# A change to a kernel

A Trainium2 kernel in raw Bass. Each change is traced through the code before it is run; then its result is given, and at the end why.

## The inputs

From the reference program:

~~~python
D_MODEL = 1024
BATCH = 1
SEQ = 256
DEPTH = 2
A_HEADS = 16
A_KV_HEADS = 4
A_HEAD_DIM = 64
A_REP = A_HEADS // A_KV_HEADS
IDX_HEADS = 8
IDX_DIM = 64
IDX_TOPK_MAX = 256
Q_BLOCK = 128
A_Q = A_HEADS * A_HEAD_DIM
A_KV = A_KV_HEADS * A_HEAD_DIM
A_IN = A_Q + 2 * A_KV + IDX_HEADS * IDX_DIM + IDX_DIM + IDX_HEADS
A_SPLITS = (A_Q, A_Q + A_KV, A_Q + 2 * A_KV, A_Q + 2 * A_KV + IDX_HEADS * IDX_DIM,
            A_Q + 2 * A_KV + IDX_HEADS * IDX_DIM + IDX_DIM)
B_HEADS = 4
B_DK = D_MODEL // 2 // B_HEADS
B_DV = D_MODEL // B_HEADS
B_GATE_RANK = 16
B_GATE_TAU = 16.0
B_CHUNK = 64
B_QK = B_HEADS * B_DK
B_V = B_HEADS * B_DV
B_IN = 2 * B_QK + 2 * B_V + B_GATE_RANK
B_SPLITS = (B_QK, 2 * B_QK, 2 * B_QK + B_V, 2 * B_QK + 2 * B_V)
D_FF = 4 * D_MODEL
ROPE_THETA = 500000.0
ROT_DIM = A_HEAD_DIM // 4
LN_EPS = 1e-5
RMS_EPS = 1e-6
DN_ALPHA = (2 * DEPTH) ** 0.25
DN_BETA = (8 * DEPTH) ** -0.25
N_A_LAYERS = (DEPTH + 1) // 2
N_B_LAYERS = DEPTH // 2
DEPTH_2 = 1
def setup_inputs(seed=0):
    out = dict(first_inputs(seed))
    for name, value in second_inputs(seed + 1).items():
        if name != "x":
            out[name + "_2"] = value
    return out
def setup_inputs(seed=0):
    import zlib
    import numpy as np
    out = dict(_drawn_inputs(seed))
    spreads = {}
    factors = {'b_b_a': 4.426,
     'b_g_norm': 8.0,
     'b_fgt_2': 32.856,
     'lam_q1_2': 4.431,
     'lam_k1_2': 3.186,
     'lam_k2_2': 2.822,
     'diff_norm_2': 2.768,
     'b_glu_2': 7.302,
     'conv_dw_b_2': 3.971,
     'conv_ln_g_2': 2.797,
     'conv_ln_b_2': 8.0,
     'b_gate_2': 8.0,
     'ffn_dw_b_2': 3.892}
    for name, (base, spread) in spreads.items():
        noise = np.random.default_rng([zlib.crc32(name.encode()), seed]).standard_normal(out[name].shape)
        drawn = base * np.exp(spread * noise) if base else spread * noise
        out[name] = __import__('jax').numpy.asarray(drawn.astype(out[name].dtype))
    for name, factor in factors.items():
        out[name] = (out[name] * factor).astype(out[name].dtype)
    return out
~~~

## The kernel

This version passes the check below. Parts that the changes do not touch are left out, as marked.

~~~python
import numpy as np
import concourse.bass as bass
from concourse import mybir
from concourse.alu_op_type import AluOpType as ALU
from contextlib import ExitStack
P = 128
S = 256
D = 1024
DB = D // P
RING = 4
UT = 16
UW = UT * P
AHEAD = 3
# ... lines 14 to 20 left out
FB = 22
# ... lines 22 to 51 left out
COUNT.update(xv0=1, xv1=1)
U0, PLACE = {}, []
for _name, _n, _at in USE:
    U0[_name] = len(PLACE)
# ... lines 56 to 59 left out
def plan():
    job, last, n = {}, {}, [0]
    def add(name, i=0, unit=None, banks=1):
        job[name, i] = n[0]
        n[0] += banks
        if unit:
            last[U0[unit] + i] = n[0] - 1
    def units(name, count, banks=1):
        for i in range(count):
            add(name, i, name, banks)
    def norm(name, mean=False):
        if mean:
            add(name + "_mean")
        add(name + "_sq"); add(name + "_rstd")
# ... lines 74 to 110 left out
    norm("pre_mix")
    units("aq", 2); add("fg")
    for name in ("ak", "av", "fq", "fk", "fv", "c", "s"):
# ... lines 114 to 122 stand in the diff
    units("fu", FB)
    for i in range(DB):
# ... lines 125 to 129 left out
JOB, LAST = plan()
# ... lines 131 to 169 left out
def build(nc, units_d, x_d, mem_d, pos_d, vec_d, const_d, narrow_a_d, narrow_b_d, narrow_f_d, w_a2_d, b_fgt_d, lam_d, out_d):
# ... lines 171 to 174 left out
    with ctx:
        def sem(name):
            return ctx.enter_context(nc.semaphore(name))
        def sbuf(name, shape, dt=f32, where=ctx):
            return where.enter_context(nc.sbuf_tensor(name, shape, dt))
# ... lines 180 to 185 left out
        xh = sbuf("xh", [P, DB, S], f32r)
# ... lines 187 to 200 left out
        ident, ones = const("ident"), const("ones", 0, P)
        lg = [sbuf(f"lg{i}", [P, 2, S]) for i in range(2)]
        pr = [sbuf(f"pr{i}", [P, 2, S]) for i in range(2)]
        pT = [sbuf(f"pT{i}", [P, 4, P]) for i in range(2)]
# ... lines 205 to 207 left out
        squares_of = pr + lg
# ... lines 209 to 243 left out
        mtmp = [mtmp0, mtmp1]
        _, mlo0, _, mhi1, mlo1, mhi0 = stage(
# ... lines 246 to 252 stand in the diff
            ("gh", [P, FB, S], f32r), ("gl", [P, FB, S], f32r), ("fpad0", [P, 2, 2 + S]), ("fpad1", [P, 2, 2 + S]),
            ("fconv", [P, 2, 2, S]), ("fth", [P, 2, S]), ("fy", [P, 2, S]))
        fpad = [fpad0, fpad1]
        lin = [ctx.enter_context(nc.psum_tensor(f"lin{i}", [P, 2, S], f32)) for i in range(RING)]
        att = [ctx.enter_context(nc.psum_tensor(f"att{i}", [P, 512], f32)) for i in range(4)]
# ... lines 258 to 261 left out
        job_done = sem("job_done")
# ... lines 263 to 267 left out
        split_hi, split_lo = sem("split_hi"), sem("split_lo")
# ... lines 269 to 271 left out
        lg_ready, neg_ready, exp_done, p_ready = sem("lg_ready"), sem("neg_ready"), sem("exp_done"), sem("p_ready")
        pT_psum, pT_sb, pv_psum, o_done = sem("pT_psum"), sem("pT_sb"), sem("pv_psum"), sem("o_done")
# ... lines 274 to 276 left out
        z_summed, centered, squared, normed = sem("z_summed"), sem("centered"), sem("squared"), sem("normed")
        shifted, near_squared, near_added, shift_squared = sem("shifted"), sem("near_squared"), sem("near_added"), sem("shift_squared")
        paired, scaled, inv_ready = sem("paired"), sem("scaled"), sem("inv_ready")
# ... lines 280 to 287 left out
        ya_squared, b_y, b_hi, b_lo = sem("ya_squared"), sem("b_y"), sem("b_hi"), sem("b_lo")
        mixed, conv_done, conv_normed, conv_tanh = sem("mixed"), sem("conv_done"), sem("conv_normed"), sem("conv_tanh")
        ff_tap, ff_conv, ff_tanh, ff_y, ff_hi, ff_lo = sem("ff_tap"), sem("ff_conv"), sem("ff_tanh"), sem("ff_y"), sem("ff_hi"), sem("ff_lo")
        dve_step, act_step = sem("dve_step"), sem("act_step")
        def counts(events):
            n, out = 0, {}
            for name, k in events:
                out[name] = n
                n += k
            return out
        SPLIT = counts([(e, 4) for e in ("x", "ao", "mlp0", "gla", "go", "mlp1", "mix", "mem", "out", "xq")] + [("xo", 2), ("ffn", 4)])
        NORMED = counts([("ln0", 4), ("ln1", 4), ("ln2", 4), ("ln3", 4), ("post_mix", 4), ("post_x", 4), ("post_ffn", 4)])
        SCALED = counts([(e, 3) for e in ("ln0", "ln1", "ln2", "ln3", "pre_mix", "mem", "post_mix", "pre_x", "post_x", "pre_ffn", "post_ffn")])
# ... lines 301 to 309 stand in the diff
        NEAR = counts([("ln0", 5), ("ln1", 6), ("ln2", 5), ("ln3", 6)])
        ADDED = {ln: 5 * i for ln, i in LN.items()}
# ... lines 312 to 320 left out
        def evacuated(eng, j, g=None):
            eng.wait_ge(evac[j % RING], per(j // RING + 1, g, 1))
        def filled(eng, j, g=None):
            eng.wait_ge(job_done, per(j + 1, g, RING))
# ... lines 325 to 327 left out
            def link(self, ins):
                ins.then_inc(self.sem, 1)
                self.n += 1
                self.eng.wait_ge(self.sem, per(self.n, self.g, self.step))
# ... lines 332 to 340 left out
        UNITS_ATT = [("D", j, t) for j in range(4) for t in range(2)] \
            + [("F", i, None) for i in range(8)] + [("X", j, None) for j in range(4)]
        ATT0 = {k: [u[0] for u in UNITS_ATT].index(k) for k in "DFX"}
# ... lines 344 to 346 left out
        def att_blocks(u):
            return [(m, b) for m in range(1 if UNITS_ATT[u][0] == "D" else 2) for b in range(att_keys(u, m) // P)]
# ... lines 349 to 351 left out
        def att_out(u):
            k, i, t = UNITS_ATT[u]
            return {"D": aqT, "F": fqT, "X": xqT}[k][:, i // 2 if k == "F" else i, att_cols(u)]
        def att_scores(u, m):
            bank, at = (m, 0) if UNITS_ATT[u][0] == "D" else (u % 2, S * m)
# ... lines 357 to 362 stand in the diff
            def load(u):
                if u - RING in DMA_LOWS:
# ... lines 365 to 380 left out
            for c in range(4):
                sp.wait_ge(normed, NORMED["post_ffn"] + c + 1)
# ... lines 383 to 404 left out
        def _(pe):
            mm = nc.tensor.matmul
            def bank(j, g=None):
                if j >= RING:
                    evacuated(pe, j - RING, g)
                return lin[j % RING]
# ... lines 411 to 418 left out
            def unit_up(u, j, g=None):
                arrived(u, g)
                o = bank(j, g)
                for m in range(2):
                    for k in range(DB):
                        last = three(o[:, m, :], tile(u, m * DB + k), (xh[:, k, :], xl[:, k, :]), k == 0, k == DB - 1)
                last.then_inc(job_done, 1)
# ... lines 426 to 475 left out
            def unit_tok(u, j):
                arrived(u)
                o = bank(j)
                for t in range(2):
                    for k in range(DB):
                        at = slice(t * P, (t + 1) * P)
# ... lines 482 to 485 left out
            def mem_quarter(name, i, q):
                u, o = U0[name] + i, lin[JOB[name, i] % RING]
                if q == 0:
                    arrived(u)
                    bank(JOB[name, i])
                n = q // 2
                for k in range(4 * (q % 2), 4 * (q % 2) + 4):
                    if name == "xk":
                        last = three(o[:, n, :], tile(u, n * DB + k), mem_part(k), k == 0, k == DB - 1)
                    else:
                        last = three(o[:, n, :], mem_part(k, slice(n * P, n * P + P)), tile(u, 2 * k, 2), k == 0, k == DB - 1)
                if q == 3:
                    last.then_inc(job_done, 1)
            def unit_wide(u, j, a):
                arrived(u)
                for b in range(2):
# ... lines 502 to 505 left out
                    last.then_inc(job_done, 1)
            def ups(name, event=None):
                for i in range(COUNT[name]):
                    if event and i == 0:
                        unit_first(U0[name], JOB[name, 0], event)
                    else:
                        unit_up(U0[name] + i, JOB[name, i])
            def have(event, n=4):
                pe.wait_ge(split_lo, SPLIT[event] + n)
            def keep_warm(n):
                for _ in range(n):
                    mm(att[0][:, 0:P], ident, ident, start=True, stop=True)
            def token_sum(o, col, block, first, last, width=P):
                flat = o[:].rearrange("p a s -> p (a s)")
                for t in range(2):
# ... lines 521 to 540 stand in the diff
                for n in range(heads):
                    for t in range(2):
# ... lines 543 to 551 stand in the diff
            def layer_norm(name):
                keep_warm(5)
                pe.wait_ge(z_summed, SUMMED[name] + DB)
                mm(bank(JOB[name + "_mean", 0])[:, 0, :], ones, zsum[:], start=True, stop=True).then_inc(job_done, 1)
# ... lines 556 to 563 left out
                last.then_inc(job_done, 1)
# ... lines 565 to 594 left out
            def forget_values(u):
                pe.wait_ge(pT_sb, u + 2)
                pe.wait_ge(o_done, u)
# ... lines 598 to 603 left out
                last.then_inc(pv_psum, 2)
            def att_transpose(u):
                pe.wait_ge(p_ready, u + 1)
                if u:
                    pe.wait_ge(pT_sb, u)
                for n, (m, b) in enumerate(att_blocks(u)):
                    last = nc.tensor.transpose(att[2][:, n * P:(n + 1) * P], pr[u % 2][:, m, b * P:(b + 1) * P], ident)
                last.then_inc(pT_psum, 1)
            def att_values(u):
                k, i, t = UNITS_ATT[u]
                pe.wait_ge(pT_sb, u + 1)
                if u:
                    pe.wait_ge(o_done, u)
                for n, (m, b) in enumerate(att_blocks(u)):
# ... lines 618 to 623 stand in the diff
            def att_step(s, u0, n):
                if s < n:
# ... lines 626 to 764 left out
            def level(l):
# ... lines 766 to 768 left out
                for hd in range(4):
                    for c in range(4):
                        at = slice(c * 64, c * 64 + 64)
# ... lines 772 to 802 left out
            def in_chunks():
                pe.wait_ge(attn_acc, 6)
                for i in range(2):
                    for n in range(2):
                        hd = 2 * i + n
                        for dv in range(2):
                            at = slice(hd * S + dv * P, hd * S + dv * P + P)
# ... lines 810 to 818 left out
            for i in range(4):
                if i == 3:
                    pe.wait_ge(kd_ready, 1)
                    for t in range(2):
# ... lines 823 to 825 left out
                        last.then_inc(job_done, 1)
# ... lines 827 to 843 left out
            last.then_inc(job_done, 1)
            keep_warm(3)
            for i in range(2):
                spread("gla", i, 2)
            keep_warm(9)
# ... lines 849 to 855 stand in the diff
            for k in range(DB):
                last = mm(o[0:8, 0, :], narrow_f[:, k, :], z[:, k, :], start=k == 0, stop=k == DB - 1)
            last.then_inc(job_done, 1)
# ... lines 859 to 876 left out
            for i in range(1, 4):
                unit_up(U0["gate0"] + i, JOB["gate0", i])
                att_step(10 + i, ATT0["D"], 16)
                if i == 1:
# ... lines 881 to 884 left out
                    last.then_inc(job_done, 1)
# ... lines 886 to 888 left out
            def branch(n, b, i):
                if i == 0:
                    pe.wait_ge(b_lo, 2 * n + 2)
                unit_wide(U0[f"br{b}"] + i, JOB[f"br{b}", i], (bhi, blo))
# ... lines 893 to 900 left out
            for i in range(4):
                unit_up(U0["gate1"] + i, JOB["gate1", i])
                if i == 1:
                    o = bank(JOB["conv_mean", 0])
                    pe.wait_ge(conv_done, 1)
# ... lines 906 to 922 stand in the diff
                if i == 0:
# ... lines 924 to 944 stand in the diff
            arrived(u)
            o = bank(j)
            for m in range(2):
                for k in range(DB):
                    last = three(o[:, m, :], tile(u, m * DB + k), (xh[:, k, :], xl[:, k, :]), k == 0, k == DB - 1)
                if m == 0:
                    evacuated(pe, JOB["xk", 0])
                    evacuated(pe, JOB["xq", 0])
# ... lines 953 to 976 stand in the diff
            for c in range(2):
                have("xo", c + 1)
                for b in range(2):
                    for m in range(2):
                        for k in (2 * c, 2 * c + 1):
                            last = three(banks[b][:, m, :], tile(U0["xo"], (2 * b + m) * 4 + k), (xh[:, k, :], xl[:, k, :]), m == k == 0, m == 1 and k == 3)
# ... lines 983 to 990 stand in the diff
                for i in range(2, 2 + RING):
                    unit_up(U0["fu"] + i, JOB["fu", i], g)
            for n in range(DB * FB):
# ... lines 994 to 996 left out
                if k == 0:
                    o = bank(JOB["fd", i])
                if i == 0:
                    pe.wait_ge(ff_lo, k + 1)
# ... lines 1001 to 1009 stand in the diff
        @block.scalar
        def _(act):
            f = nc.scalar.activation
            chain = Chain(act, act_step)
            eps_ln, eps_rms, one = const("ln_eps"), const("rms_eps"), const("one")
            def two(t, c):
                return t[:, 2 * c:2 * c + 2, :]
            def high_part(u, g=None, used=None):
                if u >= NU:
                    return
                act.wait_ge(raw_full[u % RING], per(16 * (u // RING + 1), g, 16))
                if u >= RING:
                    act.wait_ge(job_done, per(LAST[u - RING] + 1 if used is None else used, g, RING))
                if u in DMA_LOWS:
                    f(wlo[u % RING][:], raw[u % RING][:], ACT.Copy, scale=-1.0).then_inc(negated, 1)
                f(whi[u % RING][:], raw[u % RING][:], ACT.Copy).then_inc(hi_ready, 1)
# ... lines 1026 to 1028 left out
            def passed(name):
                for i in range(COUNT[name]):
                    high_part(U0[name] + i + AHEAD)
# ... lines 1032 to 1035 left out
            def split(event, src, ready, n=4):
                for c in range(n):
                    ready(c)
                    f(two(xh, c), two(src, c), ACT.Copy).then_inc(split_hi, 1)
            def squares(name, src, ready, n=4, bias=None):
                for c in range(n):
                    ready(c)
                    if bias is None:
                        last = f(squares_of[c][:], two(src, c), ACT.Square)
                    else:
                        for m in range(2):
                            last = f(squares_of[c][:, m, :], src[:, 2 * c + m, :], ACT.Square, bias=bias(2 * c + m))
                    last.then_inc(squared, 1)
            def deviation(name, over, eps, n=2):
                width = P if n == 2 else 64
                j = JOB[name + "_sq", 0]
                filled(act, j)
                if INV[name]:
                    act.wait_ge(inv_ready, INV["conv"] if name == "mem" else INV[name])
                sums = lin[j % RING][:].rearrange("p a s -> p (a s)")[:, 0:n * width].rearrange("p (n w) -> p n w", w=width)[:, :, 0]
                at = 4 if name == "mem" else 0
                f(dev[:, at:at + n], sums, ACT.Sqrt, scale=1.0 / over, bias=eps).then_inc(evac[j % RING], 1)
            def load_sqrt():
                f(sqrt_ahead[:], const("one"), ACT.Sqrt)
            def is_scaled(name):
                return lambda c: act.wait_ge(scaled, SCALED[name] + c + 1) if c < 3 else evacuated(act, JOB[name + "_rstd", 0])
            def is_normed(name):
                return lambda c: act.wait_ge(normed, NORMED[name] + c + 1)
# ... lines 1064 to 1071 left out
            def layer_norm(name, event, bias):
# ... lines 1073 to 1076 left out
                if event:
                    for c in range(4):
# ... lines 1079 to 1081 left out
                        last.then_inc(split_hi, 1)
            def att_exp(u):
                act.wait_ge(neg_ready, u + 1)
                if u >= 2:
                    act.wait_ge(pT_psum, u - 1)
# ... lines 1087 to 1091 left out
            def att_transposed(u):
                act.wait_ge(pT_psum, u + 1)
                if u >= 2:
                    act.wait_ge(pv_psum, u - 1)
                n = len(att_blocks(u))
                f(pT[u % 2][:, 0:n, :], att[2][:, 0:n * P].rearrange("p (n q) -> p n q", q=P), ACT.Copy).then_inc(pT_sb, 1)
            def att_result(u):
                k, i, t = UNITS_ATT[u]
                if k == "F" and i % 2 == 0:
                    return
# ... lines 1102 to 1107 stand in the diff
                if s < n:
                    att_exp(u0 + s)
# ... lines 1110 to 1114 left out
            split("x", h, lambda c: act.wait_ge(x_loaded, 16))
# ... lines 1116 to 1118 left out
            f(iwT[64:72, :], lin[j % RING][64:72, 0, :], ACT.Copy).then_inc(iw_rows, 1)
# ... lines 1120 to 1336 left out
            for i in range(2):
                f(two(z, i), two(aqT, i), ACT.Square).then_inc(ya_squared, 1)
# ... lines 1339 to 1348 left out
            for i in range(4):
                if i < 2:
                    act.wait_ge(mixed, 2 * i + 2)
                gates(3, i)
                if i == 0:
                    branch_split(1, sgate, lambda c: act.wait_ge(b_y, c + 1))
                att_step(16 + i, ATT0["D"], 16)
                if i == 0:
                    act.wait_ge(b_lo, 2)
                    for n in range(2):
                        act.dma_start(mem_half[n][:], mem_d[:, 4 * n:4 * n + 4, :]).then_inc(mem_loaded, 16)
# ... lines 1360 to 1366 stand in the diff
                gates(1, i)
                if i == 0:
# ... lines 1369 to 1390 stand in the diff
            passed("br2")
            split("out", z, lambda c: act.wait_ge(mixed, 12 + c + 1))
            for i in range(4):
                unit("out", i)
                j = JOB["out", i]
                f(squares_of[i][:], lin[j % RING][:], ACT.Square).then_inc(squared, 1)
                f(two(z, i), lin[j % RING][:], ACT.Copy).then_inc(evac[j % RING], 1)
# ... lines 1398 to 1400 left out
            f(two(xkT, 0), lin[JOB["xk", 0] % RING][:], ACT.Copy).then_inc(evac[JOB["xk", 0] % RING], 1)
# ... lines 1402 to 1404 left out
            f(two(xkT, 1), lin[JOB["xk", 1] % RING][:], ACT.Copy).then_inc(evac[JOB["xk", 1] % RING], 1)
# ... lines 1406 to 1409 left out
            f(xv_tok[:, :, 0:S], lin[JOB["xv0", 0] % RING][:], ACT.Copy).then_inc(evac[JOB["xv0", 0] % RING], 1)
            copy("xq", 0, two(xqT, 0))
            high_part(U0["xq"] + 1 + AHEAD)
            att_exp(ATT0["X"])
# ... lines 1414 to 1445 stand in the diff
                    u = s
                    unit("fu", u)
# ... lines 1448 to 1450 left out
                    f(fpad[u % 2][:, :, 2:], lin[j % RING][:], ACT.Copy).then_inc(evac[j % RING], 1)
# ... lines 1452 to 1456 left out
                if 1 <= s < FB + 1:
                    u = s - 1
                    act.wait_ge(ff_conv, u + 1)
                    f(fth[:, u % 2, :], fconv[:, u % 2, 0, :], ACT.Tanh, scale=0.5).then_inc(ff_tanh, 1)
                if s >= 2:
                    u = s - 2
                    act.wait_ge(ff_y, u + 1)
                    f(gh[:, u, :], fy[:, u % 2, :], ACT.Copy).then_inc(ff_hi, 1)
            load_sqrt()
            high_part(U0["fd"] + AHEAD)
            for i in range(DB):
                j = JOB["fd", i]
                filled(act, j)
                for u in range(U0["fd"] + RING, NU):
# ... lines 1471 to 1477 stand in the diff
        @block.vector
        def _(dve):
# ... lines 1480 to 1482 left out
            def two(t, c):
                return t[:, 2 * c:2 * c + 2, :]
# ... lines 1485 to 1495 left out
            def next_low(name, i=None):
                for n in range(COUNT[name]) if i is None else (i,):
                    low_part(U0[name] + n + AHEAD)
            def low(event, src, c):
# ... lines 1500 to 1512 stand in the diff
                for c in range(n):
                    ins = v.scalar_tensor_tensor(out=two(t, c), in0=over(p[:, 0, :]), scalar=-1.0 / width, in1=two(t, c), op0=ALU.mult, op1=ALU.add)
# ... lines 1515 to 1521 left out
            def scale(name, c, src, dst, g_name, i=0, at=0):
                j = JOB[name + "_rstd", 0]
                p = psum(j)
                for m in (2 * c, 2 * c + 1):
                    ins = v.scalar_tensor_tensor(out=dst[:, m - at, :], in0=src[:, m - at, :], scalar=vcol(g_name, i + m), in1=p[:, 0, :], op0=ALU.mult, op1=ALU.mult)
                if c < 3:
                    ins.then_inc(scaled, 1)
                else:
                    read_out(ins, j)
            def layer_norm(name, layer, event, g_name, b_name):
                def bias(m):
                    return vcol(b_name, DB * layer + m)
                def low_biased(c):
                    dve.wait_ge(split_hi, SPLIT[event] + c + 1)
# ... lines 1536 to 1608 left out
            def residual(name, ln):
                sq = squares_of
# ... lines 1611 to 1642 left out
                    last = v.tensor_tensor_reduce(out=lg[u % 2][:, m, 0:w], in0=att_scores(u, m), in1=mask, scale=-(128 if k == "X" else 64) ** -0.5,
                                                  scalar=3.0e38, op0=ALU.add, op1=ALU.min, accum_out=nmax[:, u % 2, m:m + 1])
# ... lines 1645 to 1769 left out
            def mlp(layer):
                for half in range(2):
# ... lines 1772 to 1789 left out
                    else:
                        ln, sq = f"ln{2 * layer + 1}", squares_of
# ... lines 1792 to 1970 left out
            def short_conv(i):
# ... lines 1972 to 1979 left out
                v.tensor_tensor(two(sgate, i), two(sgate, i), mtmp[1][:], ALU.mult).then_inc(b_y, 1)
            def branch_low(n, src):
                for c in range(2):
                    dve.wait_ge(b_hi, 2 * n + c + 1)
                    v.tensor_tensor(two(blo, c), two(src, c), two(bhi, c).bitcast(f32), ALU.subtract).then_inc(b_lo, 1)
            def branch_sum(n, b, i, event=None):
                for c in (2 * i, 2 * i + 1):
                    j = JOB[f"br{b}", 0] + c
                    t = mtmp[c % 2]
                    read_out(v.scalar_tensor_tensor(out=t[:], in0=two(gate, c), scalar=1.0, in1=psum(j)[:], op0=ALU.add, op1=ALU.mult), j)
                    evacuated(dve, j)
                    if n == 0:
                        ins = v.tensor_scalar(two(z, c), t[:], 0.5, None, ALU.mult)
                    else:
                        ins = v.scalar_tensor_tensor(out=two(z, c), in0=t[:], scalar=0.5, in1=two(z, c), op0=ALU.mult, op1=ALU.add)
                    ins.then_inc(mixed, 1)
                    dve.wait_ge(mixed, 4 * n + c + 1)
# ... lines 1997 to 2052 left out
            for i in range(2):
                next_low("br3", i)
                branch_sum(1, 3, i)
            conv_taps(TAPS * 13, 4 * CONV_K)
            next_low("gate1", 0)
# ... lines 2058 to 2068 stand in the diff
                ins = v.scalar_tensor_tensor(out=conv[:, b, :], in0=conv[:, b, :], scalar=vcol("conv_ln_g_2", b), in1=p[:, 0, :], op0=ALU.mult, op1=ALU.mult)
                if b < 3:
                    link(ins)
                else:
                    read_out(ins, j)
                    evacuated(dve, j)
            for b in range(4):
# ... lines 2076 to 2107 stand in the diff
            next_low("xq", 0)
            X = ATT0["X"]
            att_neg(X)
            att_neg(X + 1)
            att_scale(X)
            att_scale(X + 1)
            att_neg(X + 2)
# ... lines 2115 to 2129 stand in the diff
                    next_low("fu", u)
                    dve.wait_ge(ff_tap, u + 1)
# ... lines 2132 to 2150 left out
            for i in range(DB):
                j = JOB["fd", i]
                for u in range(U0["fd"] + RING, NU):
# ... lines 2154 to 2159 stand in the diff
    for pair in blocks:
        cols = np.concatenate([np.arange(c, c + P) for c in pair])
# ... lines 2162 to 2172 left out
def weight_units(i):
    a, b, w2, br = i["a_w_in"][0], i["b_w_in"][0], i["w_in_2"][0], i["w_branch_2"][0]
# ... lines 2175 to 2196 left out
    g["xo"] = tiles_wide(i["w_xo_2"][0])
# ... lines 2198 to 2229 left out
~~~

## The check

Each version is built for the chip and then run in the instruction-level simulator with its race detector on. The run must end, and the outputs must be finite and agree with the reference within bounds. A version can fail by a data race, a semaphore race, a deadlock, NaN or inf, wrong values, a read of memory that it has not written, or a refusal by the build. The simulator fills memory that was never written with NaN and refuses most reads of bytes that still belong to an earlier tile.

## Change 1, to the kernel above

~~~diff
--- before.py
+++ after.py
@@ -114,9 +114,9 @@
         units(name, COUNT[name])
     add("gate0", 0, "gate0"); add("gate0", 1, "gate0"); add("ya_sq"); add("gate0", 2, "gate0"); add("ya_rstd", 0); add("ya_rstd", 1)
     add("gate0", 3, "gate0"); units("br0", 2, 2); units("gate3", 4); units("br3", 2, 2)
-    add("gate1", 0, "gate1"); add("gate1", 1, "gate1"); add("conv_mean"); add("gate1", 2, "gate1"); add("conv_sq"); add("mem_sq")
-    add("gate1", 3, "gate1"); add("conv_rstd"); units("br1", 2, 2)
-    add("gate2", 0, "gate2"); add("mem_rstd"); add("gate2", 1, "gate2"); add("gate2", 2, "gate2"); add("gate2", 3, "gate2"); units("br2", 2, 2)
+    add("gate1", 0, "gate1"); add("gate1", 1, "gate1"); add("conv_mean"); add("gate1", 2, "gate1"); add("gate1", 3, "gate1"); add("conv_sq"); add("mem_sq")
+    add("br1", 0, "br1", 2); add("conv_rstd"); add("mem_rstd"); add("br1", 1, "br1", 2)
+    units("gate2", 4); units("br2", 2, 2)
     units("out", 4); add("post_mix_sq"); add("post_mix_rstd"); units("xk", 2)
     add("pre_x_sq"); add("pre_x_rstd"); units("xv0", 1); units("xq", 2); units("xv1", 1); units("xo", 2, 2)
     norm("post_x"); norm("pre_ffn")
@@ -246,7 +246,7 @@
             ("at_narrow_f", [P, DB, 8]), ("mlo0", [P, 4, S], f32r), ("at_gate", [P, 8, S]), ("mhi1", [P, 4, S], f32r),
             ("mlo1", [P, 4, S], f32r), ("mhi0", [P, 4, S], f32r))
         mem_half, mem_hi, mem_lo = [aqT, fkT], [mhi0, mhi1], [mlo0, mlo1]
-        mem_squares = [fv_tok[:, 0, :].rearrange("p (a s) -> p a s", s=S), fv_tok[:, 1, :].rearrange("p (a s) -> p a s", s=S), lg[0], lg[1]]
+        mem_squares = [fv_tok[:, 0, :].rearrange("p (a s) -> p a s", s=S), fv_tok[:, 1, :].rearrange("p (a s) -> p a s", s=S), lg[0][:], lg[1][:]]
         xkT, xv_tok = conv, sgate[:].rearrange("p (t a) s -> p t (a s)", t=2)
         xqT = upad[:].rearrange("p a s -> p (a s)")[:, 0:4 * S].rearrange("p (a s) -> p a s", s=S)
         gh, gl, fpad0, fpad1, fconv, fth, fy = stage(
@@ -301,9 +301,8 @@
         CENTERED = counts([("conv", 1)])
         LN = {"ln0": 0, "ln1": 1, "ln2": 2, "ln3": 3}
         SQUARED = counts([("pre_mix", 4), ("mem", 4), ("conv", 2),
-                          ("post_mix", 4), ("pre_x", 4), ("post_x", 4), ("pre_ffn", 4), ("post_ffn", 4)])
-        PAIRS = {"conv": (0, 1), }
-        PAIRED = counts([(e, len(p)) for e, p in PAIRS.items()])
+                          ("post_mix", 4), ("pre_x", 4), ("post_x", 5), ("pre_ffn", 5), ("post_ffn", 5)])
+        PAIRED = counts([("mem", 1), ("conv", 2), ("post_mix", 1), ("pre_x", 1), ("post_x", 1), ("post_ffn", 1)])
         INV = counts([(e, 1) for e in ("ln0", "ln1", "gla", "ln2", "ln3", "pre_mix", "ya", "conv", "mem", "post_mix", "pre_x",
                                        "post_x", "pre_ffn", "post_ffn")])
         SUMMED = {ln: 8 * i for ln, i in LN.items()}
@@ -357,6 +356,7 @@
             return att[bank][:, at:at + att_keys(u, m)]
         def free_after(u, kinds):
             return u - 1 if u and UNITS_ATT[u][0] in kinds and UNITS_ATT[u - 1][0] in kinds else u
+        X_BANK = [att[2], att[3], att[0], att[1]]
         block = ctx.enter_context(nc.Block())
         @block.sync
         def _(sp):
@@ -521,20 +521,24 @@
                     ins = mm(flat[:, (col + t) * width:(col + t + 1) * width], block[:, t * P:(t + 1) * P], ones[:, 0:width],
                              start=first and t == 0, stop=last and t == 1)
                 return ins
-            def square_sum(name, blocks=DB, chunks=None):
-                chunks = range(blocks // 2) if chunks is None else chunks
-                o = bank(JOB[name + "_sq", 0]) if 0 in chunks else lin[JOB[name + "_sq", 0] % RING]
-                tiles = mem_squares if name == "mem" else squares_of
-                for c in chunks:
-                    added = c in PAIRS.get(name, ())
-                    if added:
-                        pe.wait_ge(paired, PAIRED[name] + PAIRS[name].index(c) + 1)
-                    else:
-                        pe.wait_ge(squared, SQUARED[name] + c + 1)
-                    for n in range(1 if added else 2):
-                        last = token_sum(o, 0, tiles[c][:, n, :], c == n == 0, c == blocks // 2 - 1 and (added or n == 1))
-                if blocks // 2 - 1 in chunks:
-                    last.then_inc(job_done, 1)
+            def block_sum(name, block, first, last):
+                o = bank(JOB[name + "_sq", 0]) if first else lin[JOB[name + "_sq", 0] % RING]
+                ins = token_sum(o, 0, block, first, last)
+                if last:
+                    ins.then_inc(job_done, 1)
+            def pair_sums(name, n, more=0):
+                for c in range(n):
+                    pe.wait_ge(squared, SQUARED[name] + c + 1)
+                    for m in range(2):
+                        block_sum(name, squares_of[c][:, m, :], c == m == 0, not more and c == n - 1 and m == 1)
+            def last_sums(name, blocks):
+                for m in blocks:
+                    pe.wait_ge(squared, SQUARED[name] + 4 + m)
+                    block_sum(name, squares_of[3][:, m, :], False, m == 1)
+            def folded_sum(name, tile, blocks=1, more=0):
+                pe.wait_ge(paired, PAIRED[name] + 1)
+                for m in range(blocks):
+                    block_sum(name, tile[:, m, :], m == 0, not more and m == blocks - 1)
             def spread(name, i=0, heads=1):
                 pe.wait_ge(inv_ready, INV[name] + 1)
                 o = bank(JOB[name + "_rstd", i])
@@ -543,9 +547,7 @@
                         col = 2 * (i * heads + n) + t + (4 if name == "mem" else 0)
                         last = mm(o[:, n, t * P:(t + 1) * P], inv[:, col:col + 1].broadcast_to([P, P]), ident, start=True, stop=True)
                 last.then_inc(job_done, 1)
-            def norm(name, idle=6):
-                keep_warm(idle)
-                square_sum(name)
+            def spread_warm(name):
                 keep_warm(2)
                 spread(name)
                 keep_warm(11)
@@ -618,6 +620,22 @@
                     o = att[3][:, m * P:(m + 1) * P]
                     v = (av_tok if k == "D" else xv_tok)[:, b, i * P:(i + 1) * P]
                     last = mm(o, v, pT[u % 2][:, n, :], start=b == 0, stop=b == att_keys(u, m) // P - 1)
+                last.then_inc(pv_psum, 1)
+            def x_transpose(n):
+                u = ATT0["X"] + n
+                pe.wait_ge(p_ready, u + 1)
+                if n < 2:
+                    pe.wait_ge(o_done, ATT0["X"])
+                for k, (m, b) in enumerate(att_blocks(u)):
+                    last = nc.tensor.transpose(X_BANK[n][:, k * P:(k + 1) * P], pr[u % 2][:, m, b * P:(b + 1) * P], ident)
+                last.then_inc(pT_psum, 1)
+            def x_values(n):
+                u = ATT0["X"] + n
+                pe.wait_ge(pT_sb, u + 1)
+                if n >= 2:
+                    pe.wait_ge(o_done, u - 1)
+                for k, (m, b) in enumerate(att_blocks(u)):
+                    last = mm(att[2 + n % 2][:, m * P:(m + 1) * P], xv_tok[:, b, n * P:(n + 1) * P], pT[u % 2][:, k, :], start=b == 0, stop=b == 1)
                 last.then_inc(pv_psum, 1)
             def forget(u):
                 return UNITS_ATT[u][0] == "F"
@@ -849,7 +867,9 @@
             narrow_units("go", "ln2", "go")
             layer_norm("ln2")
             mlp(1)
-            norm("pre_mix")
+            keep_warm(6)
+            pair_sums("pre_mix", 4)
+            spread_warm("pre_mix")
             ups("aq", "mix")
             pe.wait_ge(mix_loaded, 48)
             o = bank(JOB["fg", 0])
@@ -906,17 +926,15 @@
                     for m in range(4):
                         last = mm(o[:, 0, :], ones, conv[:, m, :], start=m == 0, stop=m == 3)
                     last.then_inc(job_done, 1)
-                elif i == 2:
-                    square_sum("conv", 4)
-                    square_sum("mem")
-                elif i == 3:
-                    spread("conv")
-            for i in range(2):
-                branch(2, 1, i)
-            for i in range(4):
-                unit_up(U0["gate2"] + i, JOB["gate2", i])
-                if i == 0:
-                    spread("mem")
+            for c in range(2):
+                pe.wait_ge(paired, PAIRED["conv"] + c + 1)
+                block_sum("conv", squares_of[c][:, 0, :], c == 0, c == 1)
+            folded_sum("mem", mem_squares[0])
+            branch(2, 1, 0)
+            spread("conv")
+            spread("mem")
+            branch(2, 1, 1)
+            ups("gate2")
             for i in range(2):
                 branch(3, 2, i)
             for i in range(4):
@@ -924,21 +942,20 @@
                     unit_first(U0["out"], JOB["out", 0], "out")
                 else:
                     unit_up(U0["out"] + i, JOB["out", i])
-                    square_sum("post_mix", chunks=[i - 1])
             have("mem")
             mem_quarter("xk", 0, 0)
             mem_quarter("xk", 0, 1)
-            square_sum("post_mix", chunks=[3])
+            folded_sum("post_mix", squares_of[0])
             mem_quarter("xk", 0, 2)
             spread("post_mix")
             mem_quarter("xk", 0, 3)
             for q in range(4):
                 mem_quarter("xk", 1, q)
             mem_quarter("xv0", 0, 0)
-            square_sum("pre_x")
             mem_quarter("xv0", 0, 1)
+            folded_sum("pre_x", squares_of[0], 2)
+            mem_quarter("xv0", 0, 2)
             spread("pre_x")
-            mem_quarter("xv0", 0, 2)
             mem_quarter("xv0", 0, 3)
             unit_first(U0["xq"], JOB["xq", 0], "xq")
             u, j = U0["xq"] + 1, JOB["xq", 1]
@@ -953,24 +970,24 @@
                     att_logits(ATT0["X"])
                     att_logits(ATT0["X"] + 1)
             last.then_inc(job_done, 1)
+            x_transpose(0)
             mem_quarter("xv1", 0, 0)
-            mem_quarter("xv1", 0, 1)
+            x_transpose(1)
             evacuated(pe, JOB["xk", 1])
             evacuated(pe, JOB["xq", 1])
             att_logits(ATT0["X"] + 2)
             att_logits(ATT0["X"] + 3)
-            att_transpose(ATT0["X"])
+            mem_quarter("xv1", 0, 1)
+            evacuated(pe, JOB["xv0", 0])
+            x_values(0)
+            x_values(1)
             mem_quarter("xv1", 0, 2)
-            att_transpose(ATT0["X"] + 1)
-            evacuated(pe, JOB["xv0", 0])
-            att_values(ATT0["X"])
+            x_transpose(2)
             mem_quarter("xv1", 0, 3)
-            att_transpose(ATT0["X"] + 2)
-            att_values(ATT0["X"] + 1)
+            x_transpose(3)
             evacuated(pe, JOB["xv1", 0])
-            att_transpose(ATT0["X"] + 3)
-            att_values(ATT0["X"] + 2)
-            att_values(ATT0["X"] + 3)
+            x_values(2)
+            x_values(3)
             keep_warm(4)
             arrived(U0["xo"])
             banks = [bank(JOB["xo", 0] + b) for b in range(2)]
@@ -983,8 +1000,13 @@
                     if c:
                         last.then_inc(job_done, 1)
             unit_wide(U0["xo"] + 1, JOB["xo", 1], (xh, xl))
-            norm("post_x", 0)
-            norm("pre_ffn")
+            folded_sum("post_x", squares_of[0], more=1)
+            last_sums("post_x", (0, 1))
+            spread_warm("post_x")
+            keep_warm(6)
+            pair_sums("pre_ffn", 3, 1)
+            last_sums("pre_ffn", (0, 1))
+            spread_warm("pre_ffn")
             unit_first(U0["fu"], JOB["fu", 0], "ffn")
             unit_up(U0["fu"] + 1, JOB["fu", 1])
             with pe.Fori(0, (FB - 2) // RING) as g:
@@ -1001,9 +1023,10 @@
                 last = three(o[:, 0, :], tile(U0["fd"] + n // UT, n % UT), (gh[:, k, :], gl[:, k, :]), k == 0, k == FB - 1)
                 if k == FB - 1:
                     last.then_inc(job_done, 1)
-                if k == FB // 2 and i in (5, 7):
-                    square_sum("post_ffn", chunks=[0, 1] if i == 5 else [2])
-            square_sum("post_ffn", chunks=[3])
+                if k == FB // 2 and i == 7:
+                    folded_sum("post_ffn", squares_of[0], more=1)
+                    last_sums("post_ffn", (0,))
+            last_sums("post_ffn", (1,))
             keep_warm(2)
             spread("post_ffn")
             keep_warm(11)
@@ -1102,6 +1125,15 @@
                 act.wait_ge(pv_psum, u + 1)
                 n = 1 if k == "D" else 2
                 f(att_out(u), att[3][:, 0:n * P], ACT.Copy).then_inc(o_done, 2 if k == "F" else 1)
+            def x_transposed(n):
+                u = ATT0["X"] + n
+                act.wait_ge(pT_psum, u + 1)
+                if n >= 2:
+                    act.wait_ge(pv_psum, u - 1)
+                f(pT[u % 2][:], X_BANK[n][:, 0:4 * P].rearrange("p (n q) -> p n q", q=P), ACT.Copy).then_inc(pT_sb, 1)
+            def x_result(n):
+                act.wait_ge(pv_psum, ATT0["X"] + n + 1)
+                f(att_out(ATT0["X"] + n), att[2 + n % 2][:, 0:2 * P], ACT.Copy).then_inc(o_done, 1)
             def att_step(s, u0, n):
                 if 2 <= s < n + 2:
                     att_transposed(u0 + s - 2)
@@ -1360,7 +1392,7 @@
             passed("br3")
             act.wait_ge(mem_loaded, 32)
             for c in range(4):
-                f(mem_squares[c][:, :, :], two(mem_half[c // 2], c % 2), ACT.Square).then_inc(squared, 1)
+                f(mem_squares[c], two(mem_half[c // 2], c % 2), ACT.Square).then_inc(squared, 1)
             for i in range(4):
                 if i < 2:
                     act.wait_ge(mixed, 4 + 2 * i + 2)
@@ -1369,22 +1401,20 @@
                     branch_split(2, fqT, lambda c: act.wait_ge(o_done, ATT0["X"]))
                 elif i == 1:
                     squares("conv", conv, is_centered("conv", 2), 2)
-                elif i == 2:
-                    deviation("conv", 512, eps_rms)
-                    deviation("mem", D, eps_rms)
+            deviation("conv", 512, eps_rms)
+            deviation("mem", D, eps_rms)
+            high_part(U0["br1"] + AHEAD)
             for i in range(2):
                 act.wait_ge(conv_normed, i + 1)
-                if i == 0:
-                    act.wait_ge(mixed, 8)
-                f(mtmp[i][:], two(conv, i), ACT.Tanh, scale=0.5).then_inc(conv_tanh, 1)
-            passed("br1")
+                f(pr[i][:], two(conv, i), ACT.Tanh, scale=0.5).then_inc(conv_tanh, 1)
+            high_part(U0["br1"] + 1 + AHEAD)
             for i in range(4):
                 if i < 2:
                     act.wait_ge(mixed, 8 + 2 * i + 2)
                 gates(2, i)
-                if i == 0:
+                if i == 1:
                     branch_split(3, conv, lambda c: act.wait_ge(b_y, 2 + c + 1))
-                elif i == 2:
+                elif i == 0:
                     for c in range(4):
                         is_scaled("mem")(c)
                         f(two(mem_hi[c // 2], c % 2), two(mem_half[c // 2], c % 2), ACT.Copy).then_inc(split_hi, 1)
@@ -1414,32 +1444,42 @@
             att_exp(ATT0["X"] + 1)
             filled(act, JOB["xq", 1])
             f(two(xqT, 1), lin[JOB["xq", 1] % RING][:], ACT.Copy).then_inc(evac[JOB["xq", 1] % RING], 1)
-            att_transposed(ATT0["X"])
+            x_transposed(0)
+            x_transposed(1)
             att_exp(ATT0["X"] + 2)
-            att_transposed(ATT0["X"] + 1)
             att_exp(ATT0["X"] + 3)
-            att_result(ATT0["X"])
-            high_part(U0["xv1"] + AHEAD)
+            x_result(0)
+            x_result(1)
+            act.wait_ge(o_done, ATT0["X"] + 2)
+            f(two(xh, 0), two(xqT, 0), ACT.Copy).then_inc(split_hi, 1)
+            x_transposed(2)
             filled(act, JOB["xv1", 0])
             f(xv_tok[:, :, S:2 * S], lin[JOB["xv1", 0] % RING][:], ACT.Copy).then_inc(evac[JOB["xv1", 0] % RING], 1)
-            att_transposed(ATT0["X"] + 2)
-            att_result(ATT0["X"] + 1)
-            att_transposed(ATT0["X"] + 3)
-            att_result(ATT0["X"] + 2)
-            att_result(ATT0["X"] + 3)
-            split("xo", xqT, lambda c: act.wait_ge(o_done, ATT0["X"] + 2 * c + 2), 2)
-            high_part(U0["xo"] + AHEAD)
+            x_transposed(3)
+            x_result(2)
+            x_result(3)
+            act.wait_ge(o_done, ATT0["X"] + 4)
+            f(two(xh, 1), two(xqT, 1), ACT.Copy).then_inc(split_hi, 1)
+            high_part(U0["xv1"] + AHEAD)
+            load_sqrt()
             for c in range(4):
                 j = JOB["xo", 0] + c
                 if c == 2:
-                    high_part(U0["xo"] + 1 + AHEAD)
-                    load_sqrt()
+                    high_part(U0["xo"] + AHEAD)
                 filled(act, j)
-                f(squares_of[c][:], lin[j % RING][:], ACT.Square).then_inc(squared, 1)
+                if c < 3:
+                    f(squares_of[c][:], lin[j % RING][:], ACT.Square).then_inc(squared, 1)
+                else:
+                    for m in range(2):
+                        f(squares_of[c][:, m, :], lin[j % RING][:, m, :], ACT.Square).then_inc(squared, 1)
                 f(two(z, c), lin[j % RING][:], ACT.Copy).then_inc(evac[j % RING], 1)
             deviation("post_x", D, eps_rms)
-            squares("pre_ffn", h, is_normed("post_x"))
+            squares("pre_ffn", h, is_normed("post_x"), 3)
+            is_normed("post_x")(3)
+            for m in range(2):
+                f(squares_of[3][:, m, :], h[:, 6 + m, :], ACT.Square).then_inc(squared, 1)
             deviation("pre_ffn", D, eps_rms)
+            high_part(U0["xo"] + 1 + AHEAD)
             split("ffn", z, is_scaled("pre_ffn"))
             for s in range(FB + 2):
                 if s < FB:
@@ -1471,7 +1511,7 @@
                     if LAST[u - RING] == j:
                         high_part(u)
                 last = f(squares_of[i // 2][:, i % 2, :], lin[j % RING][:, 0, :], ACT.Square)
-                if i % 2:
+                if i % 2 or i == 6:
                     last.then_inc(squared, 1)
                 f(z[:, i, :], lin[j % RING][:, 0, :], ACT.Copy).then_inc(evac[j % RING], 1)
             deviation("post_ffn", D, eps_rms)
@@ -1500,13 +1540,12 @@
                 dve.wait_ge(split_hi, SPLIT[event] + c + 1)
                 v.tensor_tensor(two(xl, c), two(src, c), two(xh, c).bitcast(f32), ALU.subtract).then_inc(split_lo, 1)
             def inverse(name, n=2):
-                for c in PAIRS.get(name, ()):
-                    dve.wait_ge(squared, SQUARED[name] + c + 1)
-                    sq = squares_of[c]
-                    v.tensor_tensor(sq[:, 0, :], sq[:, 0, :], sq[:, 1, :], ALU.add).then_inc(paired, 1)
                 evacuated(dve, JOB[name + "_sq", 0])
                 at = 4 if name == "mem" else 0
                 v.reciprocal(inv[:, at:at + n], dev[:, at:at + n]).then_inc(inv_ready, 1)
+            def add_on(name, c, a, b):
+                dve.wait_ge(squared, SQUARED[name] + c + 1)
+                return v.tensor_tensor(a, a, b, ALU.add)
             def center(name, t, width, n=4):
                 j = JOB[name + "_mean", 0]
                 p = psum(j)
@@ -2058,11 +2097,20 @@
             branch_low(2, fqT)
             next_low("gate1", 1)
             center("conv", conv, 512, 2)
+            q = mem_squares
+            add_on("mem", 1, q[0], q[1])
+            link(add_on("mem", 3, q[2], q[3]))
+            link(v.tensor_tensor(q[0], q[0], q[2], ALU.add))
+            v.tensor_tensor(q[0][:, 0, :], q[0][:, 0, :], q[0][:, 1, :], ALU.add).then_inc(paired, 1)
             next_low("gate1", 2)
+            for c in range(2):
+                add_on("conv", c, squares_of[c][:, 0, :], squares_of[c][:, 1, :]).then_inc(paired, 1)
+            next_low("gate1", 3)
             inverse("conv")
-            next_low("gate1", 3)
             inverse("mem")
             is_centered("conv", 2)
+            next_low("br1", 0)
+            branch_sum(2, 1, 0)
             j = JOB["conv_rstd", 0]
             p = psum(j)
             for b in range(4):
@@ -2076,32 +2124,43 @@
                 ins = v.tensor_scalar(conv[:, b, :], conv[:, b, :], vcol("conv_ln_b_2", b), None, ALU.add)
                 if b % 2:
                     ins.then_inc(conv_normed, 1)
+            for c in range(4):
+                scale("mem", c, mem_half[c // 2], mem_half[c // 2], "norm_mem_2", at=DB // 2 * (c // 2))
+            next_low("br1", 1)
+            branch_sum(2, 1, 1)
+            next_low("gate2", 0)
             for c in range(2):
                 dve.wait_ge(conv_tanh, c + 1)
-                link(v.tensor_scalar(mtmp[c][:], mtmp[c][:], 0.5, 0.5, ALU.mult, ALU.add))
-                v.tensor_tensor(two(conv, c), two(conv, c), mtmp[c][:], ALU.mult).then_inc(b_y, 1)
+                link(v.tensor_scalar(pr[c][:], pr[c][:], 0.5, 0.5, ALU.mult, ALU.add))
+                v.tensor_tensor(two(conv, c), two(conv, c), pr[c][:], ALU.mult).then_inc(b_y, 1)
             dve.wait_ge(b_y, 4)
-            for i in range(2):
-                next_low("br1", i)
-                branch_sum(2, 1, i)
-            next_low("gate2", 0)
-            branch_low(3, conv)
-            next_low("gate2", 1)
-            for c in range(4):
-                scale("mem", c, mem_half[c // 2], mem_half[c // 2], "norm_mem_2", at=DB // 2 * (c // 2))
-            next_low("gate2", 2)
             for c in range(4):
                 dve.wait_ge(split_hi, SPLIT["mem"] + c + 1)
                 v.tensor_tensor(two(mem_lo[c // 2], c % 2), two(mem_half[c // 2], c % 2), two(mem_hi[c // 2], c % 2).bitcast(f32), ALU.subtract).then_inc(split_lo, 1)
+            next_low("gate2", 1)
+            branch_low(3, conv)
+            next_low("gate2", 2)
             next_low("gate2", 3)
             for i in range(2):
                 next_low("br2", i)
                 branch_sum(3, 2, i, "out")
             low("out", z, 3)
-            next_low("out")
+            sq = squares_of
+            next_low("out", 0)
+            next_low("out", 1)
+            link(add_on("post_mix", 1, sq[0][:], sq[1][:]))
+            next_low("out", 2)
+            link(add_on("post_mix", 2, sq[0][:], sq[2][:]))
+            next_low("out", 3)
+            link(v.tensor_tensor(sq[0][:, 0, :], sq[0][:, 0, :], sq[0][:, 1, :], ALU.add))
+            link(add_on("post_mix", 3, sq[3][:, 0, :], sq[3][:, 1, :]))
+            v.tensor_tensor(sq[0][:, 0, :], sq[0][:, 0, :], sq[3][:, 0, :], ALU.add).then_inc(paired, 1)
             inverse("post_mix")
             next_low("xk", 0)
             residual_of("post_mix", "norm_mix_post_2")
+            add_on("pre_x", 1, sq[0][:], sq[1][:])
+            link(add_on("pre_x", 3, sq[2][:], sq[3][:]))
+            v.tensor_tensor(sq[0][:], sq[0][:], sq[2][:], ALU.add).then_inc(paired, 1)
             next_low("xk", 1)
             rms("pre_x", h, z, "norm_x_pre_2", "xq")
             next_low("xv0")
@@ -2115,15 +2174,19 @@
             att_neg(X + 3)
             att_scale(X + 2)
             att_scale(X + 3)
+            low("xo", xqT, 0)
             next_low("xq", 1)
-            for c in range(2):
-                low("xo", xqT, c)
+            low("xo", xqT, 1)
             next_low("xv1")
-            next_low("xo")
+            link(add_on("post_x", 1, sq[0][:], sq[1][:]))
+            link(add_on("post_x", 2, sq[0][:], sq[2][:]))
+            v.tensor_tensor(sq[0][:, 0, :], sq[0][:, 0, :], sq[0][:, 1, :], ALU.add).then_inc(paired, 1)
             rms_residual("post_x", "norm_x_post_2")
+            next_low("xo", 0)
             for i in range(2):
                 link(v.memset(fpad[i][:, :, 0:2], 0.0))
             rms("pre_ffn", h, z, "norm_ffn_pre_2", "ffn")
+            next_low("xo", 1)
             for s in range(FB + 2):
                 if s < FB:
                     u = s
@@ -2154,6 +2217,11 @@
                     if LAST[u - RING] == j:
                         filled(dve, j)
                         low_part(u)
+                if i == 4:
+                    link(add_on("post_ffn", 1, sq[0][:], sq[1][:]))
+                elif i == 6:
+                    link(add_on("post_ffn", 2, sq[0][:], sq[2][:]))
+                    v.tensor_tensor(sq[0][:, 0, :], sq[0][:, 0, :], sq[0][:, 1, :], ALU.add).then_inc(paired, 1)
             rms_residual("post_ffn", "norm_ffn_post_2")
 def tiles_up(w, blocks):
     out = []
~~~

### Trace

**Step 1, the hunks in order.**
- plan: gate1_2, gate1_3, conv_sq, mem_sq, br1_0, conv_rstd, mem_rstd, br1_1, gate2 is the new bank order. The total is unchanged.
- mem_squares becomes four APs.
- SQUARED gets 5 each for post_x, pre_ffn and post_ffn. PAIRED is rewritten and PAIRS goes.
- X_BANK gives the X transposes att2, att3, att0, att1.
- PE: block_sum, pair_sums, last_sums, folded_sum, spread_warm, x_transpose and x_values; the conv/mem, out, xk/xv0, X, xo and fd stretches are re-ordered.
- ACT: x_transposed, x_result, later deviations, tanh into pr, an earlier mem split, moved high_part calls, split squares.
- DVE: add_on folds and moved next_low, scale, branch_sum and low calls.

**Step 2, ring banks.** Let gate1_0 be J. Then conv_mean is J+2, gate1_2 J+3, gate1_3 J+4, conv_sq J+5, mem_sq J+6, br1_0 J+7/J+8, conv_rstd J+9, mem_rstd J+10, br1_1 J+11/J+12, gate2 from J+13. PE issues exactly in that order, so job_done counts match. J+9 waits for J+5 and J+10 for J+6, both evacuated by `deviation`. J+11 and J+12 wait for DVE's `branch_sum(2, 1, 0)`. J+13 waits for the conv scale's `read_out`, J+14 for `scale("mem", ...)`, J+15/16 for `branch_sum(2, 1, 1)`. Each is issued on its engine before anything that depends on the later job.

**Step 3, is there a cycle in conv/mem?** DVE centres conv, folds mem (paired 1), folds conv (paired 2, 3), then runs `inverse`. PE waits for 2, 3, then 1: PAIRED has mem 0, conv 1. DVE's `next_low("gate1", 3)` wants gate2_0, whose freeing job is gate1_2 at J+3; PE passes that before its paired waits. `next_low("br1", 0)` wants gate2_1; ACT's `high_part(U0["br1"] + AHEAD)` follows the deviations and waits only for gate1_3. `next_low("br1", 1)` wants gate2_2; ACT issues it after both tanhs, whose conv_normed counts DVE gave earlier. `next_low("gate2", 0)` wants gate2_3 and br1_1's J+12, just consumed. ACT's `gates(2, 0)` needs mixed 10, given by the first branch_sum, and J+13; the mem split there needs scaled counts and mem_rstd's evacuation, both already issued. `gates(2, 1)` needs mixed 12, then branch_split(3) needs b_y 3 and 4, which wait only for conv_tanh. No cycle.

**Step 4, pr as the tanh target.** pr[0] and pr[1] hold conv's squares. The overwrite waits for conv_normed, which follows `inverse("conv")`, which follows evacuation of conv_sq by ACT itself after `filled(act, j)`. PE's reads are done. DVE reads pr before b_y, and the next writer is the `out` square, which needs z sums that DVE issues later. bhi is rewritten by branch_split(3) after `gates(2, 0)` saw J+13, beyond br1's last J+12; blo after DVE itself read J+12. The stage that places mhi/mlo is partly left out; the split moved from gate2's third trip to its first, and at that point br1 has been fully read, but the older occupants cannot be named from the print.

**Step 5, folds on one engine.** Does any fold read a result with no wait? For mem, q0+=q1 is unlinked, then q2+=q3 is linked; the wait on the second covers the first on the in-order DVE queue, the pattern that `scale` also uses with one increment for two instructions. The Trainium skill's Vector engine page says a same-engine read-after-write is not safe without a semaphore or an intervening op; the wait stands here. Then q0+=q2 is linked before the half fold. pre_x has the same unlinked and linked pair, then sq0+=sq2 as its last add. post_mix links sq0+=sq1, sq0+=sq2, the half fold, and the sq3 fold before the last add. post_x and post_ffn link twice. All are closed. Operands are SBUF fp32 and legal.

**Step 6, squared and paired counts.** Bases: pre_mix 0, mem 4, conv 8, post_mix 10, pre_x 14, post_x 18, pre_ffn 23, post_ffn 28. post_x increments three times and then twice: 5; last_sums waits for 22 and 23. pre_ffn: 26 after three, then 27 and 28. post_ffn increments at i = 1, 3, 5, 6, 7: 29 to 33. DVE at i 4 waits for 30 (i=3), at i 6 for 31 (i=5); PE waits for 32 (i=6) during i=7, and 33 after. Paired ends post_mix 4, pre_x 5, post_x 6, post_ffn 7. Start flags: only the first block with t=0 starts, and exactly one block closes each sum: post_x at m=1, pre_ffn at m=1 since `more` keeps pair_sums open, post_ffn in the final call.

**Step 7, out to xv0.** With out at K, post_mix_sq is K+4, rstd K+5, xk K+6/7, pre_x K+8/9, xv0 K+10. xk0's closing quarter still follows the spread, and xv0's q3 follows `spread("pre_x")`, so increments stay in order. DVE's `next_low("out", 3)` before the fold wants xv0 and out_2; ACT gives its high part around out_3. PE's xk quarters before folded_sum need xk_0, supplied by `next_low("out", 1)`. The unprinted ACT lines must hold the post_mix deviation, needing only the fold.

**Step 8, cross attention banks.** X starts at unit 16, so logits 16..19 use att0, att1, att0, att1. x_transpose(0) and (1) write att2 and att3 after o_done 16. x_values(0) writes att2 after pT_sb 17, the copy that read it; x_values(1) writes att3 after pT_sb 18. x_transpose(2) writes att0 after p_ready 19: scaling follows exp, which follows att_neg's read of att0. x_transpose(3) on att1 likewise with 20. x_values(2) adds o_done 17, x_values(3) adds 18: the results have been read. keep_warm(4) then writes att0; x_values(2) already waited for pT_sb 19, the copy out of att0. No bank conflict is left.

**Step 9, pT, pr and order.** x_transposed(0) has no pv wait; pT[0] was last read by values of unit 14 or 15. x_transpose(0) stands after those matmuls on PE, and the Trainium skill's TensorE page has MATMULs complete in program order, so pT_psum 17 covers them. x_transposed(2) waits for pv_psum 17, (3) for 18. att_exp(18) waits for pT_psum 17, att_exp(19) for 18. ACT reaches x_transposed(1) before exp(18); x_transpose(1) needs p_ready 18, which follows exp(17), already issued. PE then gives logits 18 and 19. No cycle.

**Step 10, split of xo and late units.** xh chunk 0 is overwritten after `filled(act, JOB["xq", 1])`, the last reader of the old xh. DVE's low of chunk 0 waits for split_hi and does not hold back x_values(2), since att_scale(19) precedes it. High parts go xo_1, fu_0, fu_1, fu_2, in unit order; DVE asks in the same order. fu_2 stands before `split("ffn")` and needs only xo_0's jobs and its load.

At fd i=7 the sum's bank is the one after fd_7 if the left-out lines 125 to 129 keep the sum after the fd jobs, which the old order of increments implies; it then waits for fd_4's evacuation.

**Step 11, weighing.** No fault was found. The riskiest new access is x_transpose(2) into the logits bank att0, closed by `pe.wait_ge(p_ready, u + 1)`. The remaining doubt lies in unprinted stage aliases and in left-out callers of removed names. The forecast is that the version passes.

Verdict before the run: it passes the check (chance of passing: 83 in 100).

### Result

The version failed with a data race.

~~~text
PsumBankConflict: PSUM bank conflict (core 0): DVE READ(lin0) and the earlier PE WRITE(lin0) both use PSUM bank 0, partitions 0-31, and nothing orders them: the earlier instruction is PE instruction #7106 and engine DVE is only synchronized with PE instructions through #7016.
Prior Instruction I-7206 :  PE Matmult out=[dt.float32@lin0_set+256:[[512, 128], [1, 256]]] in=[dt.float32r@xh_set+1280:[[2048, 128], [1, 256]], dt.float32r@wlo0_set+1664:[[2048, 128], [1, 128]]] start_tensor_calc=False stop_tensor_calc=False tile_size=(128, 128) tile_position=(0, 0) 
Current Instruction I-13291 : DVE TensorScalarPtr wait:S[job_done]>=213 out=[dt.float32@mtmp0_set:[[512, 128], [1, 512]]] in=[dt.float32@gate_set+1024:[[2048, 128], [1, 512]], 1, dt.float32@lin0_set:[[512, 128], [1, 512]]] op0=AluOpType.add reverse0=False op1=AluOpType.mult reverse1=False apply_transpose=False is_tensor_scalar_addr=False is_scalar_tensor_tensor=True is_tensor_tensor_scan=False negate_second_output=False  update:S[evac0]++1
~~~

## Trying a fix

DVE reads lin0 after job_done>=213, so its job is 212; `gate_set+1024` and mtmp0 make it chunk c=2 of `branch_sum`. PE's earlier write with wlo0 and xh into lin0+256 is a gate `unit_up`. `branch_sum` takes `j = JOB[f"br{b}", 0] + c`, which needs both br jobs adjacent. The change's plan line puts conv_rstd and mem_rstd between them: with gate1_0 at J, c=2 gives J+9, conv_rstd's bank, already released by the conv scale, so PE may write gate2_0 (J+13) there. The product belongs in J+11. Chunk 3 likewise takes J+10 for J+12. The repair here numbers banks from each unit's own job, as PE's `branch` does. Mending the index keeps the new order. xo's `JOB["xo", 0] + c` stays adjacent.

~~~diff
--- before.py
+++ after.py
@@ -2024,5 +2024,5 @@
             def branch_sum(n, b, i, event=None):
                 for c in (2 * i, 2 * i + 1):
-                    j = JOB[f"br{b}", 0] + c
+                    j = JOB[f"br{b}", i] + c % 2
                     t = mtmp[c % 2]
                     read_out(v.scalar_tensor_tensor(out=t[:], in0=two(gate, c), scalar=1.0, in1=psum(j)[:], op0=ALU.add, op1=ALU.mult), j)
~~~

For br1 the second call now reads J+11 and J+12 and increments their evac semaphores, so J+9 and J+10 are evacuated once, by the two scales, and gate2_2 and gate2_3 wait for the right reads. The other branches hold four adjacent jobs, so their indices do not move. No count or space is added. The remaining risk is a second fault in the reordered cross attention or mem stretch, or in an alias that is left out, which this early stop hid. Chance of passing: 82 in 100.

The patched version passed the check.

The run bears out the index: the race is gone and the whole program passes, though the patched version was not run on a chip. The patch cures the fault, since each product of br1's second unit is now read in the bank that PE's `branch` fills. It adds no wait and gives up neither an overlap nor a part of the change. No other printed line shows this slip. The change's other hunks passed only together, and none is proven alone.

## Why change 1 failed

The rule is that the reader of a job must name the number that the plan gave that job. `branch_sum` derives the second unit's number from the first unit's, and before the change `units("br1", 2, 2)` protected it by keeping the four jobs contiguous.

A chip would be harmed. The product is wrong by the code. The Trainium skill's PSUM page says that a TensorE write and a VectorE read at once in one bank and quadrant raise an error, and that colliding reads mostly get wrong data. J+11 and J+12 would also never be evacuated, so gate2_2 could not start (not run).

The trace in hindsight. Step 2 went wrong. It laid out br1_0 at J+7/J+8 and br1_1 at J+11/J+12 correctly, then credited J+15/16 to `branch_sum(2, 1, 1)` by the call's arguments, without putting c = 2 into the printed index. Its closing sentence, that each such release is issued on its engine, is false for J+11 and J+12 for the same reason.

Step 3's "br1_1's J+12, just consumed" and step 4's "blo after DVE itself read J+12" rest on the same assumption and are false. Step 3's "No cycle" does not clear the stretch either: J+15 and J+16 need evacuations of J+11 and J+12 that no instruction of the failing version gives, a stall from missing increments and not from a cycle. Step 11's "No fault was found" follows from these. The doubt about unprinted aliases was misplaced, for the deciding line stands in the printed, unchanged part of `branch_sum`.

To carry over. When a change inserts jobs between the units of a group in a bank ring, evaluate every consumer's job index, in unchanged helpers too, for the group's second unit: a base plus offset holds only while the group is contiguous.
